# Four-quadrant placement of the small triangular-inverse matmuls in the chunk solve, with per-unit partition sides, a flipped copy of two factors and a joint TM/TT evacuation

A Trainium2 kernel in raw Bass, reviewed for correctness before it was run.

## The reference

~~~python
import math
import jax, jax.numpy as jnp
from jax import lax
import numpy as np
D_MODEL = 2048
BATCH = 1
SEQ = 256
DEPTH = 1
MIX_WIDTH = D_MODEL
RWKV_WIDTH = MIX_WIDTH // 2
RWKV_HEAD_DIM = 64
RWKV_HEADS = RWKV_WIDTH // RWKV_HEAD_DIM
DECAY_LORA = max(32, int(round(1.8 * RWKV_WIDTH ** 0.5 / 32)) * 32)
AAA_LORA = max(32, int(round(1.8 * RWKV_WIDTH ** 0.5 / 32)) * 32)
GATE_LORA = max(32, int(round(0.6 * RWKV_WIDTH ** 0.8 / 32)) * 32)
RWKV_COLS = 3 * RWKV_WIDTH + DECAY_LORA + AAA_LORA + GATE_LORA
DIFF_WIDTH = MIX_WIDTH - RWKV_WIDTH
DIFF_HEAD_DIM = 64
DIFF_V_DIM = 2 * DIFF_HEAD_DIM
DIFF_HEADS = DIFF_WIDTH // DIFF_V_DIM
DIFF_COLS = 3 * DIFF_WIDTH
IN_COLS = RWKV_COLS + DIFF_COLS
D_FF = 4 * D_MODEL
ROPE_THETA = 10000.0
Q_BLOCK = 128
LN_EPS = 1e-5
RWKV_GN_EPS = 64e-5
SUBLN_EPS = 1e-5
DEEPNORM_ALPHA = (2 * DEPTH) ** 0.25
DEEPNORM_BETA = (8 * DEPTH) ** -0.25
kernel_name = "hymba_rwkv7_diffattn_deepnorm"
def _layer_norm(x, gain, bias):
    xf = x.astype(jnp.float32)
    mean = xf.mean(-1, keepdims=True)
    var = jnp.square(xf - mean).mean(-1, keepdims=True)
    return ((xf - mean) * lax.rsqrt(var + LN_EPS) * gain + bias).astype(x.dtype)
def _token_shift(p):
    return jnp.pad(p, ((0, 0), (1, 0), (0, 0)))[:, :-1]
def _rwkv7_mixer(proj, mu, w0, w_up, a0, a_up, g_up, k_k, k_a, r_k, gn_gain, gn_bias):
    B, S, _ = proj.shape
    H, N = RWKV_HEADS, RWKV_HEAD_DIM
    p = proj.astype(jnp.float32)
    mixed = p + (_token_shift(p) - p) * mu
    splits = [RWKV_WIDTH, 2 * RWKV_WIDTH, 3 * RWKV_WIDTH,
              3 * RWKV_WIDTH + DECAY_LORA, 3 * RWKV_WIDTH + DECAY_LORA + AAA_LORA]
    r, k, v, w_d, a_d, g_d = jnp.split(mixed, splits, axis=-1)
    w = -jax.nn.softplus(-(w0 + jnp.tanh(w_d) @ w_up)) - 0.5
    decay = jnp.exp(-jnp.exp(w))
    a = jax.nn.sigmoid(a0 + a_d @ a_up)
    g = jax.nn.sigmoid(g_d) @ g_up
    heads = lambda t: t.reshape(B, S, H, N)
    kk = heads(k * k_k)
    kk = kk / jnp.maximum(jnp.sqrt(jnp.sum(jnp.square(kk), -1, keepdims=True)), 1e-12)
    k = k * (1.0 + (a - 1.0) * k_a)
    r_h, k_h, v_h, w_h, a_h = heads(r), heads(k), heads(v), heads(decay), heads(a)
    def step(state, inp):
        r_t, w_t, k_t, v_t, kk_t, a_t = inp
        sa = jnp.einsum('bhij,bhj->bhi', state, -kk_t)
        state = (state * w_t[..., None, :]
                 + sa[..., :, None] * (kk_t * a_t)[..., None, :]
                 + v_t[..., :, None] * k_t[..., None, :])
        return state, jnp.einsum('bhij,bhj->bhi', state, r_t)
    xs = tuple(jnp.moveaxis(t, 1, 0) for t in (r_h, w_h, k_h, v_h, kk, a_h))
    _, y = lax.scan(step, jnp.zeros((B, H, N, N), jnp.float32), xs)
    y = jnp.moveaxis(y, 0, 1)
    mean = y.mean(-1, keepdims=True)
    var = jnp.square(y - mean).mean(-1, keepdims=True)
    y = ((y - mean) * lax.rsqrt(var + RWKV_GN_EPS)).reshape(B, S, RWKV_WIDTH) * gn_gain + gn_bias
    bonus = (jnp.sum(r_h * k_h * r_k, -1, keepdims=True) * v_h).reshape(B, S, RWKV_WIDTH)
    return ((y + bonus) * g).astype(proj.dtype)
def _rotary_tables(positions):
    inv_freq = ROPE_THETA ** (-jnp.arange(0, DIFF_HEAD_DIM, 2, dtype=jnp.float32) / DIFF_HEAD_DIM)
    ang = positions.astype(jnp.float32)[..., None] * inv_freq
    return jnp.cos(ang)[:, :, None, None, :], jnp.sin(ang)[:, :, None, None, :]
def _apply_rotary(t, cos, sin):
    t1, t2 = jnp.split(t.astype(jnp.float32), 2, axis=-1)
    return jnp.concatenate([t1 * cos - t2 * sin, t2 * cos + t1 * sin], -1)
def _diff_attention(proj, cos, sin, lq1, lk1, lq2, lk2, subln_gain, lambda_init):
    B, S, _ = proj.shape
    H, d = DIFF_HEADS, DIFF_HEAD_DIM
    q, k, v = jnp.split(proj, [DIFF_WIDTH, 2 * DIFF_WIDTH], axis=-1)
    q = _apply_rotary(q.reshape(B, S, H, 2, d), cos, sin).transpose(0, 2, 3, 1, 4)
    k = _apply_rotary(k.reshape(B, S, H, 2, d), cos, sin).transpose(0, 2, 3, 1, 4)
    v = v.reshape(B, S, H, DIFF_V_DIM).transpose(0, 2, 1, 3).astype(jnp.float32)
    lam = (jnp.exp(jnp.sum(lq1.astype(jnp.float32) * lk1))
           - jnp.exp(jnp.sum(lq2.astype(jnp.float32) * lk2)) + lambda_init)
    scale = d ** -0.5
    key_pos = jnp.arange(S)
    def query_block(i):
        start = i * Q_BLOCK
        qb = lax.dynamic_slice_in_dim(q, start, Q_BLOCK, axis=3)
        s = jnp.einsum('bhcqd,bhckd->bhcqk', qb, k) * scale
        q_pos = start + jnp.arange(Q_BLOCK)
        s = jnp.where(key_pos[None, :] <= q_pos[:, None], s, -1e30)
        p = jax.nn.softmax(s, axis=-1)
        attn = p[:, :, 0] - lam * p[:, :, 1]
        return jnp.einsum('bhqk,bhkd->bhqd', attn, v)
    out = lax.map(query_block, jnp.arange(S // Q_BLOCK))
    out = out.transpose(1, 0, 3, 2, 4).reshape(B, S, H, DIFF_V_DIM)
    out = out * lax.rsqrt(jnp.square(out).mean(-1, keepdims=True) + SUBLN_EPS) * subln_gain
    out = out * (1.0 - lambda_init)
    return out.reshape(B, S, DIFF_WIDTH).astype(proj.dtype)
def setup_inputs(seed: int = 0) -> dict:
    key = jax.random.key(seed)
    ks = jax.random.split(key, 26)
    L = DEPTH
    def nrm(k, shape, scale):
        return jax.random.normal(k, shape, jnp.float32) * scale
    col_scale = np.ones((IN_COLS,), np.float32)
    col_scale[2 * RWKV_WIDTH:3 * RWKV_WIDTH] = DEEPNORM_BETA
    col_scale[RWKV_COLS + 2 * DIFF_WIDTH:] = DEEPNORM_BETA
    x = nrm(ks[0], (BATCH, SEQ, D_MODEL), 1.0)
    positions = jnp.tile(jnp.arange(SEQ, dtype=jnp.int32)[None, :], (BATCH, 1))
    w_in = nrm(ks[1], (L, D_MODEL, IN_COLS), D_MODEL ** -0.5) * jnp.asarray(col_scale)
    mu_shift = jax.random.uniform(ks[2], (L, RWKV_COLS), jnp.float32)
    rwkv_w0 = jax.random.uniform(ks[3], (L, RWKV_WIDTH), jnp.float32, -6.5, -1.5)
    rwkv_w_up = nrm(ks[4], (L, DECAY_LORA, RWKV_WIDTH), 0.5 * DECAY_LORA ** -0.5)
    rwkv_a0 = nrm(ks[5], (L, RWKV_WIDTH), 0.5)
    rwkv_a_up = nrm(ks[6], (L, AAA_LORA, RWKV_WIDTH), AAA_LORA ** -0.5)
    rwkv_g_up = nrm(ks[7], (L, GATE_LORA, RWKV_WIDTH), GATE_LORA ** -0.5)
    rwkv_k_k = 0.85 + nrm(ks[8], (L, RWKV_WIDTH), 0.05)
    rwkv_k_a = 1.0 + nrm(ks[9], (L, RWKV_WIDTH), 0.05)
    rwkv_r_k = nrm(ks[10], (L, RWKV_HEADS, RWKV_HEAD_DIM), 0.1)
    rwkv_gn_gain = 1.0 + nrm(ks[11], (L, RWKV_WIDTH), 0.05)
    rwkv_gn_bias = nrm(ks[12], (L, RWKV_WIDTH), 0.02)
    diff_lambda_q1 = nrm(ks[13], (L, DIFF_HEAD_DIM), 0.1)
    diff_lambda_k1 = nrm(ks[14], (L, DIFF_HEAD_DIM), 0.1)
    diff_lambda_q2 = nrm(ks[15], (L, DIFF_HEAD_DIM), 0.1)
    diff_lambda_k2 = nrm(ks[16], (L, DIFF_HEAD_DIM), 0.1)
    diff_subln_gain = 1.0 + nrm(ks[17], (L, DIFF_V_DIM), 0.05)
    w_out = nrm(ks[18], (L, MIX_WIDTH, D_MODEL), MIX_WIDTH ** -0.5 * DEEPNORM_BETA)
    ln1_gain = 1.0 + nrm(ks[19], (L, D_MODEL), 0.05)
    ln1_bias = nrm(ks[20], (L, D_MODEL), 0.02)
    w_ff1 = nrm(ks[21], (L, D_MODEL, D_FF), D_MODEL ** -0.5 * DEEPNORM_BETA)
    w_ff2 = nrm(ks[22], (L, D_FF, D_MODEL), D_FF ** -0.5 * DEEPNORM_BETA)
    ln2_gain = 1.0 + nrm(ks[23], (L, D_MODEL), 0.05)
    ln2_bias = nrm(ks[24], (L, D_MODEL), 0.02)
    return {
        'x': x, 'positions': positions, 'w_in': w_in, 'mu_shift': mu_shift,
        'rwkv_w0': rwkv_w0, 'rwkv_w_up': rwkv_w_up, 'rwkv_a0': rwkv_a0, 'rwkv_a_up': rwkv_a_up,
        'rwkv_g_up': rwkv_g_up, 'rwkv_k_k': rwkv_k_k, 'rwkv_k_a': rwkv_k_a, 'rwkv_r_k': rwkv_r_k,
        'rwkv_gn_gain': rwkv_gn_gain, 'rwkv_gn_bias': rwkv_gn_bias,
        'diff_lambda_q1': diff_lambda_q1, 'diff_lambda_k1': diff_lambda_k1,
        'diff_lambda_q2': diff_lambda_q2, 'diff_lambda_k2': diff_lambda_k2,
        'diff_subln_gain': diff_subln_gain, 'w_out': w_out,
        'ln1_gain': ln1_gain, 'ln1_bias': ln1_bias, 'w_ff1': w_ff1, 'w_ff2': w_ff2,
        'ln2_gain': ln2_gain, 'ln2_bias': ln2_bias,
    }
def reference(x, positions, w_in, mu_shift, rwkv_w0, rwkv_w_up, rwkv_a0, rwkv_a_up,
              rwkv_g_up, rwkv_k_k, rwkv_k_a, rwkv_r_k, rwkv_gn_gain, rwkv_gn_bias,
              diff_lambda_q1, diff_lambda_k1, diff_lambda_q2, diff_lambda_k2,
              diff_subln_gain, w_out, ln1_gain, ln1_bias, w_ff1, w_ff2, ln2_gain, ln2_bias):
    cos, sin = _rotary_tables(positions)
    for l in range(DEPTH):
        lambda_init = 0.8 - 0.6 * math.exp(-0.3 * l)
        proj = x @ w_in[l]
        y_rwkv = _rwkv7_mixer(proj[..., :RWKV_COLS], mu_shift[l], rwkv_w0[l], rwkv_w_up[l],
                              rwkv_a0[l], rwkv_a_up[l], rwkv_g_up[l], rwkv_k_k[l], rwkv_k_a[l],
                              rwkv_r_k[l], rwkv_gn_gain[l], rwkv_gn_bias[l])
        y_diff = _diff_attention(proj[..., RWKV_COLS:], cos, sin, diff_lambda_q1[l],
                                 diff_lambda_k1[l], diff_lambda_q2[l], diff_lambda_k2[l],
                                 diff_subln_gain[l], lambda_init)
        mix = jnp.concatenate([y_rwkv, y_diff], axis=-1) @ w_out[l]
        x = _layer_norm(DEEPNORM_ALPHA * x + mix, ln1_gain[l], ln1_bias[l])
        h = jnp.square(jax.nn.relu(x @ w_ff1[l])) @ w_ff2[l]
        x = _layer_norm(DEEPNORM_ALPHA * x + h, ln2_gain[l], ln2_bias[l])
    return x
_drawn_inputs = setup_inputs
def setup_inputs(seed=0):
    import zlib
    import numpy as np
    out = dict(_drawn_inputs(seed))
    spreads = {}
    factors = {'rwkv_w_up': 8.0,
     'rwkv_k_k': 29.387,
     'rwkv_k_a': 5.435,
     'rwkv_gn_gain': 6.133,
     'rwkv_gn_bias': 28.647,
     'diff_lambda_q1': 3.738,
     'diff_lambda_k1': 5.661,
     'diff_lambda_q2': 3.682,
     'diff_lambda_k2': 5.097,
     'diff_subln_gain': 4.336,
     'ln1_bias': 2.854,
     'ln2_bias': 2.838}
    for name, (base, spread) in spreads.items():
        noise = np.random.default_rng([zlib.crc32(name.encode()), seed]).standard_normal(out[name].shape)
        drawn = base * np.exp(spread * noise) if base else spread * noise
        out[name] = __import__('jax').numpy.asarray(drawn.astype(out[name].dtype))
    for name, factor in factors.items():
        out[name] = (out[name] * factor).astype(out[name].dtype)
    return out
~~~

## The kernel before

This version passed the check below.

Parts that the change does not touch are left out, as marked.

~~~python
import math
from contextlib import ExitStack
import numpy as np
import concourse.bass as bass
from concourse import mybir
ALU = mybir.AluOpType
ACT = mybir.ActivationFunctionType
F32 = mybir.dt.float32
F32R = mybir.dt.float32r
I32 = mybir.dt.int32
AX_X = mybir.AxisListType.X
P = 128
D = 2048
S = 256
TT_ = S // P
DFF = 4 * D
RW = D // 2
HD = 64
NB = RW // P
DH = 8
KT = D // P
C = 64
NC = S // C
LORA_W, LORA_A, LORA_G = 64, 64, 160
RCOLS = 3 * RW + LORA_W + LORA_A + LORA_G
ALPHA = 2.0 ** 0.25
LAMBDA_INIT = 0.8 - 0.6 * math.exp(-0.3 * 0)
LN_EPS, GN_EPS, SUB_EPS = 1e-5, 64e-5, 1e-5
DECAY = math.exp(-0.5)
NEG = -1e30
UNITS = 32
SLAB = 2048
G_LORA, N_LORA = 0, 3
G_MIX = G_LORA + N_LORA
N_RKV, N_QK = 3 * RW // 256, 8
N_MIX = N_RKV + N_QK
G_QK = G_MIX + 2 * N_RKV
G_VD = G_MIX + 2 * N_MIX
G_OUT = G_VD + 8
# ... lines 40 to 42 left out
G_END = G_FF2 + DFF // P
NST, NHL = 4, 2
V_MU, V_KK, V_KA, V_RK, V_A0, V_GG, V_GB, V_SG, V_INVF, V_SIGN, V_GNEPS, V_SUBEPS, V_LNEPS = (
    0, 27, 35, 43, 51, 59, 67, 75, 76, 77, 78, 79, 80)
V_IN = 81
V_OMMU, V_OMKA, V_G08 = 81, 108, 116
V_ALL = 120
C_SU, C_IU, C_ID, C_BD = 0, P, 2 * P, 3 * P
C_CSU, C_CIU, C_CID = 4 * P, 4 * P + C, 4 * P + 2 * C
C_SMALL = 4 * P + 3 * C
N_LEV = 7
C_LEV = C_SMALL
C_ATT = C_LEV + N_LEV * C
C_SUMW = C_ATT + 384
C_SEL = C_SUMW + 48
C_ALL = C_SEL + 2 * NB * P
# ... lines 59 to 89 left out
def build(nc, t):
    ctx = ExitStack()
    with ctx:
        BASE, SL_BYTES = 16512, 8192
        SMALL = BASE + 25 * SL_BYTES
        def at(name, slot, shape, dtype=F32, byte=0):
            return nc.alloc_sbuf_tensor_at(name, shape, dtype, offset=BASE + slot * SL_BYTES + byte)
        def small(name, col, shape, dtype=F32):
            return nc.alloc_sbuf_tensor_at(name, shape, dtype, offset=SMALL + 4 * col)
        def sem(name):
            return ctx.enter_context(nc.semaphore(name))
# ... lines 101 to 107 left out
        wup = at("wup", 12, [65, RW])
        aup = at("aup", 12, [P, RW], byte=4096)
        sig = at("sig", 13, [P, TT_, RW])
        kr = at("kr", 14, [P, NB, TT_, 2, P])
# ... lines 112 to 118 left out
        cosb = at("cosb", 24, [P, S])
        sinb = at("sinb", 24, [P, S], byte=1024)
        angt = [at(f"angt{i}", 24, [P, S], byte=2048 + 1024 * i) for i in range(3)]
        posi = at("posi", 24, [P, S], I32, byte=5120)
        rot = at("rot", 12, [P, 2, S])
        sqt = at("sqt", 13, [P, 2, S])
        inv = at("inv", 13, [P, 2, S], byte=2048)
        rkt_ = at("rkt_", 13, [P, 2, S], byte=4096)
        yt = at("yt", 13, [P, NB, S])
        oshi = [at("oshi0", 16, [P, NB, S], F32R), at("oshi1", 14, [P, NB, S], F32R)]
        oslo = [at("oslo0", 17, [P, NB, S], F32R), at("oslo1", 15, [P, NB, S], F32R)]
        gate_s = at("gate_s", 8, [P, NB, S])
        amask = at("amask", 12, [P, 3 * P], byte=2048)
        lamv = at("lamv", 12, [P, 4, HD], byte=3584)
        lamt = at("lamt", 12, [P, 2, HD], byte=4608)
        sm = at("sm", 13, [P, 2, 3 * P])
        pr = at("pr", 13, [P, 2, 3 * P], byte=3072)
        att = at("att", 13, [P, 3 * P], byte=6144)
        attT = [at(f"attT{h}", 16, [P, 3 * P], byte=1536 * h) for h in range(5)]
        attT += [at(f"attT{h}", 12, [P, 3 * P], byte=5120 + 1536 * (h - 5)) for h in (5, 6)]
        attT += [at("attT7", 22, [P, 3 * P])]
        otok = at("otok", 23, [P, TT_, RW])
        osq = [at(f"osq{a}", 22, [P, 4, P], byte=2048 + 2048 * a) for a in range(TT_)]
        osum = small("osum", 888, [P, TT_, DH])
        levc = at("levc", 13, [P, N_LEV, C], byte=6144)
        ATs = [at("AT01", 24, [P, UNITS // 2, C], byte=2048), at("AT23", 13, [P, UNITS // 2, C])]
        TM = at("TM", 16, [P, UNITS, C])
        TT = at("TT", 18, [P, UNITS, C])
        XM = [at("XM0", 24, [P, 8, C], byte=6144), at("XM1", 12, [P, 8, C], byte=5120)]
        kbt = at("kbt", 8, [P, UNITS, C])
        vtm = at("vtm", 9, [P, NB, TT_, P])
        btm = at("btm", 10, [P, NB, TT_, P])
        ktm = at("ktm", 24, [P, NB, TT_, P])
        z1 = at("z1", 22, [P, NB, TT_, P])
        um = at("um", 23, [P, NB, TT_, P])
        kttm = at("kttm", 11, [P, NB, TT_, P])
        pm = at("pm", 20, [P, UNITS, C])
        mt = [None, at("mt1", 11, [P, NB, C]), at("mt2", 11, [P, NB, C], byte=2048)]
        st = [None] + [at(f"st{c}", 8, [P, NB, C], byte=2048 * (c - 1)) for c in range(1, NC)]
        rbt = at("rbt", 12, [P, UNITS, C])
        rkt = at("rkt", 13, [P, UNITS, C])
        sel16 = at("sel16", 21, [2 * NB, NB, P])
        ginv = at("ginv", 21, [2 * NB, S], byte=4096)
        sumg = at("sumg", 21, [P, 32], byte=5120)
        yf = at("yf", 20, [P, NB, S])
        gup = at("gup", 10, [P, 2, RW])
        gsq = at("gsq", 24, [P, NB, S])
        xres = at("xres", 22, [P, TT_, D])
# ... lines 167 to 179 left out
        hs = small("hs", 888, [P, 2, S])
        shi = [at(f"shi{i}", 24, [P, 2, S], F32R, byte=2048 * i) for i in range(2)]
        slo = [at(f"slo{i}", 24, [P, 2, S], F32R, byte=4096 + 2048 * i) for i in range(2)]
        gam = small("gam", 1912, [P, NB, NC])
        mx = small("mx", 1944, [P, 2, 4])
# ... lines 185 to 190 left out
        ps = ctx.enter_context(nc.psum_tensor("ps", [P, 8, 512], F32))
# ... lines 192 to 207 left out
        s_sq, s_ss, s_nrm = sem("kk_squares"), sem("kk_sums"), sem("kk_norms")
        s_ew = sem("elementwise_step")
        s_rk, s_bon, s_kk, s_pl = sem("bonus_terms"), sem("bonus_sums"), sem("kk_ready"), sem("pool_step")
        s_bonv = sem("bonus_ready")
        s_vdc = sem("v_copied")
        s_lamd = sem("lambda_step")
        s_lame = sem("lambda_exps")
        s_sc, s_smd, s_exp, s_at, s_atc, s_o, s_oc = (
            sem("scores_ready"), sem("masked_scores_ready"), sem("probs_ready"), sem("attention_transposed"),
            sem("attention_T_copied"), sem("four_heads_out"), sem("four_heads_copied"))
        s_attn, s_attd = sem("attention_ready"), sem("attention_step")
        s_osum, s_osd, s_orc, s_on, s_ot = (
            sem("head_square_sums"), sem("head_roots"), sem("head_inverses"), sem("heads_normalised"),
            sem("heads_turned"))
        s_ohi, s_olo = [sem("diff_hi_ready"), sem("rwkv_hi_ready")], [sem("diff_lo_ready"), sem("rwkv_lo_ready")]
        s_init = [sem("eyes_loaded_first_groups"), sem("eyes_loaded_second_groups")]
        s_px, s_xm, s_ptx, s_upd = ([sem(f"{name}_stream{i}") for i in range(2)] for name in (
            "level_x", "level_x_masked", "level_products", "level_done"))
        s_rdx, s_rdm = sem("read_out_products"), sem("read_out_masked")
        s_tr, s_trc = sem("transposed"), sem("transposed_copied")
        s_kb, s_kbm, s_z1p, s_z1 = sem("kb_products"), sem("kb_masked"), sem("z1_products"), sem("z1_ready")
        s_trd = sem("transposed_copied_vector")
        s_pp, s_pc, s_up, s_uc = sem("p_products"), sem("p_copied"), sem("u_products"), sem("u_ready")
        s_mt, s_mtd, s_rp, s_rd = sem("step_products"), sem("step_ready"), sem("read_products"), sem("read_ready")
        s_w, s_ms, s_st, s_yp = sem("state_inputs"), sem("state_products"), sem("state_ready"), sem("y_first_products")
        s_y, s_yc = sem("y_products"), sem("y_copied")
        s_sumg, s_sel16, s_ginv, s_bc = (
            sem("norm_windows_loaded"), sem("norm_rows_loaded"), sem("gn_inverses"), sem("gn_spread"))
        s_gs = sem("gate_copied")
        s_mean, s_cen, s_gsq, s_var, s_sd, s_gn, s_gate, s_yg = (
            sem("gn_means"), sem("gn_centred"), sem("gn_squares"), sem("gn_vars"), sem("gn_roots"),
            sem("gn_step"), sem("gate_ready"), sem("rwkv_out_ready"))
        s_ahi, s_alo = sem("moving_hi_ready"), sem("moving_lo_ready")
        s_row, s_ln, s_std, s_rs, s_nrmq, s_nrmd, s_gq, s_lnd, s_lnp, s_lnk = (
            sem("row_sums_ready"), sem("ln_moments"), sem("ln_roots"), sem("ln_scales"), sem("ln_normalised"), sem("ln_normalised_vector"),
            sem("ln_gained"), sem("ln_done_vector"), sem("ln_done_pool"), sem("ln_chain"))
        s_pg = sem("ln_gained_pool")
# ... lines 245 to 257 left out
        SU, IU, ID = cst[:, C_SU:C_SU + P], cst[:, C_IU:C_IU + P], cst[:, C_ID:C_ID + P]
        BD = cst[:, C_BD:C_BD + P]
        CSU, CIU, CID = (cst[:, o:o + C] for o in (C_CSU, C_CIU, C_CID))
        M1, M1T = levc[:, 0, :], levc[:, 6, :]
        def mask(ap):
            return ap.bitcast(I32)
        def banks(a, n=2, lo=0, hi=512):
            return ps[:, a:a + n, lo:hi]
        def unit(b, hp, a):
            return (b // 2) * 8 + hp * 4 + (b % 2) * 2 + a
        def chunk_rows(c):
            return slice(C * c, C * c + C)
        def chunk_cols(a, c):
            return slice(P * a + C * c, P * a + C * c + C)
        STREAM = ((0, 2), (1, 3))
        FIRST_SLAB = (1, 8)
        def solve_at(q):
            for turn, q0 in enumerate(FIRST_SLAB):
                if q == q0:
                    return turn, 0
                if q0 + 2 <= q < q0 + 7:
                    return turn, q - q0 - 1
            return None
        def turn_bank(h):
            return 4 + h % 2
        HALF = D // 2
        LAST_PAIR = DFF // P - 2
        def out_bank(a, q):
            return (6, 4, 2, 0)[q] + a
        TURN_BANK = (0, 2, 0, 2, 0, 0, 0, 4)
        READ_BANK = (2, 4, 4, 2)
        HEAD_BANK = (2, 3, 6, 7)
        WIDE = range(G_OUT + 11, G_FF1 + 2)
        def buf(g):
            return g % (4 if g in WIDE else NHL)
        def ff1_bank(k):
            return 2 - 2 * k
        def at_group(s):
            return ATs[s // 2][:, 8 * (s % 2):8 * (s % 2) + 8, :]
        def group(x, s):
            return x[:, 8 * s:8 * s + 8, :]
        def hr(hp):
# ... lines 300 to 305 left out
        def _(sp):
            def slab(n, k, src):
                if not (isinstance(n, int) and n < NST):
                    sp.wait_ge(s_lo, n - (NST - 1))
                sp.dma_start(stage[k % NST][:, :], src).then_inc(s_stage[k % NST], 16)
# ... lines 311 to 336 left out
            def eyes(n):
                half = slice(16 * n, 16 * n + 16)
                sp.wait_ge(s_pl, 8 * n + 8)
                for dst in (ATs[n][:, :, :], TM[:, half, :], TT[:, half, :]):
                    sp.dma_start(dst, t["eyes"][:, 0:16 * C].rearrange("p (u q) -> p u q", q=C)).then_inc(s_init[n], 16)
            slabs(4, 2, 6, t["w_in"][4:, :, :])
# ... lines 343 to 379 left out
        def _(pe):
            def mm(out, lhsT, rhs, start=True, stop=True):
                return pe.matmul(out, lhsT, rhs, start=start, stop=stop, skip_group_check=True)
            def halves_ready(g):
                pe.wait_ge(s_hi, g + 1)
                pe.wait_ge(s_lo, g + 1)
            def both(bank, w, cols, k):
                mm(ps[:, bank, :], whi[w][:, cols], acts[:, k, :, :].rearrange("p h q -> p (h q)"), start=(k == 0),
                   stop=False)
                return mm(ps[:, bank, 0:S], wlo[w][:, cols], acthi[:, k, :], start=False, stop=(k == KT - 1))
            def pairs(b0, g, k0):
                for s in range(2):
                    halves_ready(g + s)
# ... lines 393 to 395 left out
                    last.then_inc(s_used, 1)
            def chunk(b0, g, k0, width=256, slabs=2, ready=None):
                kts = SLAB // width
                for s in range(slabs):
                    w = (k0 + s) % NHL
                    halves_ready(g + s)
                    for j in range(kts):
# ... lines 403 to 405 left out
                        for fb in range(width // P):
                            acc = ps[:, b0 + fb, 0:S]
                            cols = slice(j * width + fb * P, j * width + fb * P + P)
                            mm(acc, whi[w][:, cols], acthi[:, k, :], start=(k == 0), stop=False)
# ... lines 410 to 436 left out
            for n in range(2 * NB):
                b, bk = n % NB, 4 + n % 4
                if n < 4:
                    pe.wait_ge(s_sig, n + 1)
                else:
                    pe.wait_ge(s_itemd, n - 3)
                if n < NB:
                    mm(ps[:, bk, 0:S], aup[64:128, P * b:P * b + P], wa[64:128, :]).then_inc(s_item, 1)
                else:
                    for a in range(TT_):
                        last = mm(ps[:, bk, 256 * a:256 * a + 256], sig[:, a, P * b:P * b + P],
                                  cst[:, C_SU:C_SU + 2 * P])
                    last.then_inc(s_item, 1)
            for j in range(NB // 2):
                for c in range(3):
# ... lines 452 to 457 left out
                    if c == 2:
                        pe.wait_ge(s_rk, j + 1)
                        mm(ps[:, 6 + j % 2, :], BD, rkt_[:, :, :]).then_inc(s_bon, 1)
            def pairs_by_head(s, bk, left, right):
                for side, (lhs, rhs) in enumerate((left, right)):
                    for j in range(4):
                        b, a, o = 2 * s + j // 2, j % 2, 256 * side + C * j
                        for c in range(2):
                            for hp in range(2):
                                last = mm(ps[chunk_rows(c), bk + hp, o:o + C], lhs(hp, b, a, c), rhs(hp, b, a, c))
                return last
            def tb(hp, b, a, c):
                return bt[hr(hp), b, chunk_cols(a, c)]
            def tki(hp, b, a, c):
                return ki[hr(hp), b, chunk_cols(a, c)]
            def tk(hp, b, a, c):
                return kr[hr(hp), b, a, 0, chunk_rows(c)]
            def tr(hp, b, a, c):
                return kr[hr(hp), b, a, 1, chunk_rows(c)]
            def halves_of(bk, a0, b0):
                for c0 in range(2):
                    for j in range(4):
                        for c, jj, bank in ((c0, j, bk), (1 - c0, 4 + j, bk + 1)):
                            rows_ = chunk_rows(c)
                            last = mm(ps[chunk_rows(1 - c), bank, C * j:C * j + C], a0[rows_, jj, :], b0[rows_, jj, :])
                return last
            def level_x(st, turn, lev):
                s, bk = STREAM[st][turn], 4 + 2 * st
                if lev == 0:
                    if turn == 0:
                        pe.wait_ge((s_nrm, s_bonv)[st], NB // 2)
                    else:
                        pe.wait_ge(s_upd[st], 5)
                    pe.wait_ge(s_pl, 4 * s + 4)
                    last = pairs_by_head(s, bk, (tk, tb), (tb, tk))
                else:
                    if lev == 1:
                        pe.wait_ge(s_xm[st], 6 * turn + 1)
                    else:
                        pe.wait_ge(s_upd[st], 5 * turn + lev - 1)
                    last = halves_of(bk, at_group(s), group(TM, s))
                last.then_inc(s_px[st], 1)
            def level_t(st, turn, lev):
                s, bk = STREAM[st][turn], 4 + 2 * st
                xm, tt = XM[st], group(TT, s)
                pe.wait_ge(s_xm[st], 6 * turn + lev + 1)
                if lev == 5:
                    last = halves_of(bk, xm, tt)
                else:
                    for j in range(8):
                        for r, out, bank, a0, b0 in ((0, 1, 0, tt, xm), (1, 0, 0, tt, xm), (0, 0, 1, xm, tt), (1, 1, 1, xm, tt)):
                            rows_ = chunk_rows(r)
                            last = mm(ps[chunk_rows(out), bk + bank, C * j:C * j + C], a0[rows_, j, :], b0[rows_, j, :])
                last.then_inc(s_ptx[st], 1)
            for q in range(2 * N_QK):
                m, g, s = N_RKV + q // 2, G_QK + q, q % 2
                if s == 0:
                    pe.wait_ge(s_free, m + 1)
                halves_ready(g)
                work = solve_at(q)
                for j in range(8):
                    if work and j in (1, 3):
                        level_x(j // 2, *work)
                    if work and work[1] and j in (5, 7):
                        level_t(j // 2 - 2, *work)
                    k = 8 * s + j
                    for fb in range(2):
                        last = both(2 * (m % 2) + fb, g % NHL, slice(256 * j + fb * P, 256 * j + fb * P + P), k)
                last.then_inc(s_used, 1)
            def scores(h):
                pe.wait_ge(s_rotd, DH // 2 + h // 2 + 1)
                if h == 0:
                    pe.wait_ge(s_upd[1], 10)
                else:
                    pe.wait_ge(s_smd, h)
                for a in range(TT_):
# ... lines 534 to 538 left out
            def turn_weights(h):
                pe.wait_ge(s_attn, h + 1)
                if h >= 2:
                    pe.wait_ge(s_atc, h - 1)
                else:
                    pe.wait_ge(s_upd[0], 10)
                for j in range(3):
                    last = pe.transpose(ps[:, turn_bank(h), P * j:P * j + P], att[:, P * j:P * j + P], ID)
                last.then_inc(s_at, 1)
            def mix_values(i):
                pe.wait_ge(s_atc, 4 * i + 4)
                pe.wait_ge(s_vdc, 2 * i + 2)
                if i == 0:
                    pe.wait_ge(s_smd, DH)
                else:
                    pe.wait_ge(s_oc, 1)
                for h in range(4 * i, 4 * i + 4):
# ... lines 556 to 580 left out
            TURNED_SRC = (lambda b, a: kr[:, b, a, 0, :], lambda b, a: krv[:, 2 * NB + b, tok(a)],
                          lambda b, a: bt[:, b, tok(a)], lambda b, a: ki[:, b, tok(a)])
            def turned(i, bk):
                for k in range(2):
                    for b2 in range(2):
# ... lines 586 to 590 left out
            def turned_read(i):
                pe.wait_ge(s_trc, i + 1)
                pe.wait_ge(s_trd, i + 1)
            def read_out(s, bk):
                pairs_by_head(s, bk, (tb, tr), (tki, tr)).then_inc(s_rdx, 1)
            def heads_turned(p):
                pe.wait_ge(s_on, p // 2 + 1)
# ... lines 598 to 706 left out
            STATE_BANK = (3, 0, 1)
# ... lines 708 to 867 left out
            for g in range(G_OUT + 6, G_FF1 - 2):
                out_rows(g, range(4), by_tile=(g - G_OUT) in (9, 11, 13))
            def turn(a, G):
                pe.wait_ge((s_nrmq, s_nrmd)[G % 2], 2 * a + G // 2 + 1)
                if a:
# ... lines 873 to 876 left out
                last.then_inc(s_xt, 1)
            def both_of_tile(bank, w, cols, k, a):
                out = ps[:, bank, :].rearrange("p (h q) -> p h q", h=2)[:, :, tok(a)]
                mm(out, whi[w][:, cols], acts[:, k, :, tok(a)], start=(k == 0), stop=False)
# ... lines 881 to 913 left out
            NG = DFF // P // 4
# ... lines 915 to 948 left out
        def _(act):
            def A(out, in_, func, **kw):
                return act.activation(out, in_, func, **kw)
            def hi(g, k0):
                act.wait_ge(s_stage[k0 % NST], (g - k0) * 4 + 16 * (k0 // NST + 1))
                if not (isinstance(g, int) and g < 2):
                    act.wait_ge(s_used, g - 1)
                A(whi[k0 % NHL][:, :], stage[k0 % NST][:, :], ACT.Copy).then_inc(s_hi, 1)
            def hi_wide(g):
                act.wait_ge(s_stage[g % NST], 16 * (g // NST + 1))
                if g - 4 > G_OUT + 8:
                    act.wait_ge(s_used, g - 3)
                A(whi[buf(g)][:, :], stage[g % NST][:, :], ACT.Copy).then_inc(s_hi, 1)
            def split(src, g, n, h):
                act.wait_ge(s_used, g - 1)
                A(shi[h][:, :, :], src, ACT.Copy).then_inc(s_ahi, 1)
            def x_hi(j):
                act.wait_ge(s_x[j], 16)
                A(acthi[:, 4 * j:4 * j + 4, :], xstage[:, 4 * j:4 * j + 4, :], ACT.Copy).then_inc(s_xhi, 1)
            x_hi(0)
            hi(0, 0)
# ... lines 970 to 974 left out
            act.wait_ge(s_used, 2)
            A(wa[:, :], ps[:, 0, 0:S], ACT.Copy, scale=col(V_OMMU, 24))
            A(sg[0][:, :], ps[:, 1, 0:S], ACT.Copy, scale=col(V_OMMU, 25)).then_inc(s_mix, 1)
            hi(3, 3)
            act.wait_ge(s_free, 1)
            A(wt[0:64, :], wa[0:64, :], ACT.Tanh).then_inc(s_lora, 1)
            act.wait_ge(s_used, 3)
            A(sg[1][:, :], ps[:, 2, 0:S], ACT.Copy, scale=col(V_OMMU, 26)).then_inc(s_mix, 1)
            A(sg[0][:, :], sg[0][:, :], ACT.Sigmoid).then_inc(s_lora, 1)
            act.wait_ge(s_free, 2)
# ... lines 985 to 988 left out
            for n in range(2 * NB):
                b, bk = n % NB, 4 + n % 4
                if n == NB:
                    hi(G_MIX + 1, G_MIX + 1)
                act.wait_ge(s_item, n + 1)
                if n < NB:
                    A(bt[:, b, :], ps[:, bk, 0:S], ACT.Sigmoid, bias=col(V_A0, b)).then_inc(s_itemd, 1)
                else:
                    A(kr[:, b, :, :, :].rearrange("p a e q -> p (a e q)"), ps[:, bk, :], ACT.Exp, scale=-DECAY)
                    A(e2[:, b, :].rearrange("p (a q) -> p a q", a=TT_),
                      ps[:, bk, :].rearrange("p (a e q) -> p a e q", a=TT_, e=2)[:, :, 1, :],
                      ACT.Exp, scale=DECAY).then_inc(s_itemd, 1)
            act.wait_ge(s_ang, 9)
            A(sinb[:, :], angt[0][:, :], ACT.Sin).then_inc(s_sin, 1)
            A(cosb[:, :], angt[2][:, :], ACT.Sin).then_inc(s_sin, 1)
            def low_copied(m):
                act.wait_ge(s_used, G_MIX + 2 * m + 2)
                act.wait_ge(s_free, m + 2)
                A(hs[:, :, :], banks(2 * (m % 2), 2, S, 2 * S), ACT.Copy).then_inc(s_plow, 1)
            for j in range(NB // 2):
                for c in range(3):
# ... lines 1010 to 1021 left out
                    hi(g + 3, g + 3)
                    act.wait_ge(s_psum, m + 1)
                    for fb in range(2):
                        blk = NB * c + 2 * j + fb
                        last = A(krv[:, blk, :], hs[:, fb, :], ACT.Copy, scale=col(V_OMMU, blk))
                    last.then_inc(s_mix, 1)
            def rot_copied(n):
                act.wait_ge(s_psum, N_RKV + n + 1)
                if n:
                    act.wait_ge(s_rotd, n)
                for j in range(4):
                    o, s = 32 * j, 32 * (j ^ 1)
                    last = A(rot[o:o + 32, :, :], hs[s:s + 32, :, :], ACT.Copy)
                last.then_inc(s_rotc, 1)
            def level_done(st, turn, lev):
                s, bk = STREAM[st][turn], 4 + 2 * st
                act.wait_ge(s_ptx[st], 5 * turn + lev)
                if lev < 5:
                    A(group(TM, s).rearrange("p u q -> p (u q)"), ps[:, bk, :], ACT.Copy)
                    A(group(TT, s).rearrange("p u q -> p (u q)"), ps[:, bk + 1, :], ACT.Copy).then_inc(s_upd[st], 1)
                else:
                    A(group(TT, s).rearrange("p (k u) q -> p k (u q)", k=2), banks(bk, 2, 0, 256), ACT.Copy
                      ).then_inc(s_upd[st], 1)
            for q in range(1, 2 * N_QK):
                if q % 2 == 0:
                    low_copied(N_RKV + q // 2 - 1)
                hi(G_QK + q + 1, G_QK + q + 1)
                if q % 2 == 0:
                    rot_copied(q // 2 - 1)
                work = solve_at(q)
                if work and work[1]:
                    level_done(0, *work)
                    level_done(1, *work)
            low_copied(N_MIX - 1)
            hi(G_VD + 1, G_VD + 1)
            rot_copied(N_QK - 1)
            def probs(h):
                act.wait_ge(s_smd, h + 1)
# ... lines 1060 to 1068 left out
            def weights_turned(h):
                act.wait_ge(s_at, h + 1)
                A(attT[h][:, :], ps[:, turn_bank(h), 0:3 * P], ACT.Copy).then_inc(s_atc, 1)
            def values_mixed(i):
                act.wait_ge(s_o, i + 1)
                for a in range(TT_):
                    A(otok[:, a, 512 * i:512 * i + 512], ps[:, 6 + a, :], ACT.Copy)
                    last = A(osq[a][:, :, :].rearrange("p h q -> p (h q)"), ps[:, 6 + a, :], ACT.Square)
                last.then_inc(s_oc, 1)
# ... lines 1078 to 1081 left out
            def heads_hi(p):
                act.wait_ge(s_ot, p + 1)
                A(oshi[0][:, 2 * p:2 * p + 2, :].rearrange("p h q -> p (h q)"), ps[:, HEAD_BANK[p], :], ACT.Copy,
                  scale=col(V_G08)).then_inc(s_ohi[0], 1)
            def values_copied(m):
                act.wait_ge(s_used, G_VD + 4 * m + 4)
                act.wait_ge(s_rotd, N_QK)
                for a in range(TT_):
                    A(vd[:, a, 512 * m:512 * m + 512], ps[:, 2 * m + a, :], ACT.Copy).then_inc(s_vdc, 1)
            act.wait_ge(s_lamd, 2)
            A(lam[:, 0:2], lam[:, 0:2], ACT.Exp).then_inc(s_lame, 1)
# ... lines 1093 to 1102 left out
            def turned(i):
                act.wait_ge(s_tr, 2 * i + 1)
                A((kttm, vtm, btm, ktm)[i // 2][:, 4 * (i % 2):4 * (i % 2) + 2, :, :].rearrange("p b a q -> p (b a q)"),
                  ps[:, TURN_BANK[i], :], ACT.Copy).then_inc(s_trc, 1)
            turned(0)
            values_copied(1)
# ... lines 1109 to 1131 left out
            for g in range(4):
                if g % 2 == 0:
                    act.wait_ge(s_z1p, g // 2 + 1)
                A(z1[:, 2 * g:2 * g + 2, :, :].rearrange("p b a q -> p (b a q)"), ps[:, 4 * (g // 2) + g % 2, :],
                  ACT.Copy).then_inc(s_z1, 1)
            p_copied(2)
            p_copied(3)
            hi(G_OUT + 1, G_OUT + 1)
            for g in range(4):
                act.wait_ge(s_up, g + 1)
                A(um[:, 2 * g:2 * g + 2, :, :].rearrange("p b a q -> p (b a q)"), ps[:, 4 * (g // 2) + g % 2, :],
                  ACT.Copy).then_inc(s_uc, 1)
            def copied(g):
                act.wait_ge(s_y, 2 * (g // 2) + 2)
                A(yf[:, 2 * g:2 * g + 2, :].rearrange("p b (a c q) -> p c (b a) q", a=TT_, c=2),
                  banks((4, 2)[g // 2], 2, 256 * (g % 2), 256 * (g % 2) + 256).rearrange("p c (u q) -> p c u q", q=C),
                  ACT.Copy).then_inc(s_yc, 1)
            def squared(g):
                act.wait_ge(s_cen, g + 1)
                A(gsq[:, 2 * g:2 * g + 2, :], yf[:, 2 * g:2 * g + 2, :], ACT.Square).then_inc(s_gsq, 1)
            def gate_copied(g):
                act.wait_ge(s_gate, g + 1)
                A(gate_s[:, 2 * g:2 * g + 2, :].rearrange("p b q -> p (b q)"), ps[:, 2, :], ACT.Copy).then_inc(s_gs, 1)
            def rwkv_hi(g):
                act.wait_ge(s_yg, g + 1)
                A(oshi[1][:, 2 * g:2 * g + 2, :], yt[:, 2 * g:2 * g + 2, :], ACT.Copy).then_inc(s_ohi[1], 1)
            hi(G_OUT + 2, G_OUT + 2)
            copied(0)
# ... lines 1160 to 1188 left out
            def x1_hi(a, G):
                act.wait_ge(s_x1f, 16 * a + 4 * G + 4)
                ks = slice(4 * G, 4 * G + 4)
                A(acthi[:, ks, tok(a)], x1f[:, ks, tok(a)], ACT.Copy).then_inc(s_x1h, 1)
            for a in range(TT_):
                root(0, a)
# ... lines 1195 to 1201 left out
            def ff1(i, k, last=False):
# ... lines 1203 to 1207 left out
                act.wait_ge(s_used, i * 4 + (k0 + 2))
                A(hid[:, bass.ds(i * 4 + 2 * k, 2), :], ps[:, b0:b0 + 2, S:2 * S], ACT.Copy).then_inc(s_low, 1)
            for k in range(2):
                ff1(0, k)
# ... lines 1212 to 1214 left out
            for k in range(2):
                if k == 1:
                    act.wait_ge(s_ff, 1)
                    A(shi[0][:, :, :], hid[:, 0:2, :], ACT.Copy).then_inc(s_ahi, 1)
                ff1(N_FF1 // 2 - 1, k, k == 1)
            NG = DFF // P // 4
# ... lines 1221 to 1230 left out
            for n in range(LAST_PAIR - 2, LAST_PAIR + 2):
                g = G_FF2 + n
                if n == LAST_PAIR + 1:
                    act.wait_ge(s_stage[g % NST], 16 * (g // NST + 1))
                    A(whi_end[:, :], stage[g % NST][:, :], ACT.Copy).then_inc(s_hi, 1)
                else:
                    hi(g, g)
# ... lines 1238 to 1249 left out
        def _(dve):
# ... lines 1251 to 1286 left out
            MAGIC = 1.5 * 2 ** 23
# ... lines 1288 to 1323 left out
            def halves_added(m):
                dve.wait_ge(s_plow, m + 1)
                TTn(hs[:, :, :], banks(2 * (m % 2), 2, 0, S), hs[:, :, :], ALU.add).then_inc(s_psum, 1)
            for j in range(NB // 2):
                two = slice(2 * j, 2 * j + 2)
                K, R, E = krv[:, two, :], krv[:, NB + 2 * j:NB + 2 * j + 2, :], 5 * j
# ... lines 1330 to 1360 left out
                        blk = NB * c + 2 * j + fb
                        out = krv[:, blk, 1:S]
                        last = STT(out, hs[:, fb, 0:S - 1], col(V_MU, blk), out, ALU.mult, ALU.add)
                    last.then_inc(s_free, 1)
            bonus_and_kk(NB // 2 - 1)
            def over8(ap):
                return ap.unsqueeze(1).unsqueeze(1).broadcast_to([P, 2, 4, C])
            def by_head(x):
                return x.rearrange("p (h u) q -> p h u q", h=2)
            def sides(bk):
                return (banks(bk, 2, o, o + 256).rearrange("p h (u q) -> p h u q", q=C) for o in (0, 256))
            def level_x(st, turn, lev):
                s, bk = STREAM[st][turn], 4 + 2 * st
                ab, bb = sides(bk)
                dve.wait_ge(s_px[st], 6 * turn + lev + 1)
                if lev == 0:
                    if st == 0:
                        dve.wait_ge(s_init[turn], 48)
                    dve.copy_predicated(by_head(at_group(s)), mask(over8(CSU)), bb)
                    dve.copy_predicated(by_head(group(TM, s)), mask(over8(M1)), ab)
                    for c in range(2):
                        rows_, out = chunk_rows(c), chunk_rows(1 - c)
                        last = dve.copy_predicated(by_head(group(TT, s))[out], mask(over8(M1T)[out]), bb[rows_])
                    last.then_inc(s_xm[st], 1)
                else:
                    TTn(by_head(XM[st]), ab, over8(levc[:, lev, :]), ALU.mult).then_inc(s_xm[st], 1)
            def rotary(n):
                dve.wait_ge(s_rotc, n + 1)
                out = qk[:, 2 * n:2 * n + 2, :]
                TTn(out, hs[:, :, :], over(cosb[:, :], 2), ALU.mult).then_inc(s_free, 1)
                TTn(rot[:, :, :], rot[:, :, :], over(sinb[:, :], 2), ALU.mult).then_inc(s_rotm, 1)
                dve.wait_ge(s_rotm, n + 1)
                dve.wait_ge(s_free, 2 + N_RKV + n + 1)
                TTn(out, out, rot[:, :, :], ALU.add).then_inc(s_rotd, 1)
            dve.wait_ge(s_levc, 16)
            for q in range(1, 2 * N_QK):
                work = solve_at(q)
                if q % 2 == 0:
                    halves_added(N_RKV + q // 2 - 1)
                if work and work[1]:
                    level_x(0, *work)
                lo(G_QK + q + 1, G_QK + q + 1)
                if work and not work[1]:
                    level_x(0, *work)
                if work:
# ... lines 1406 to 1466 left out
            def read_out(s):
                ab, bb = sides(READ_BANK[s])
                dve.wait_ge(s_rdx, s + 1)
                TTn(by_head(group(rbt, s)), ab, over8(CIU), ALU.mult)
                TTn(by_head(group(rkt, s)), bb, over8(CIU), ALU.mult).then_inc(s_rdm, 1)
            def head_sums(i):
                dve.wait_ge(s_oc, i + 1)
# ... lines 1474 to 1606 left out
            FIRST_SWEEP = ((0, 0), (0, 1), (1, 0), (1, 1))
# ... lines 1608 to 1641 left out
            def ff1(i, k, last=False):
# ... lines 1643 to 1651 left out
                h2 = hid[:, bass.ds(i * 4 + 2 * k, 2), :]
                TTn(h2, ps[:, b0:b0 + 2, 0:S], h2, ALU.add).then_inc(s_sum, 1)
                dve.wait_ge(s_sum, i * 2 + (k + 1))
                STT(h2, h2, 0.0, h2, ALU.max, ALU.mult).then_inc(s_ff, 1)
# ... lines 1656 to 1664 left out
            NG = DFF // P // 4
# ... lines 1666 to 1712 left out
        def _(pool):
            PT = pool.tensor_tensor
            with pool.Fori(0, NB // 2) as j:
# ... lines 1716 to 1719 left out
                pool.wait_ge(s_kk, j + 1)
                PT(bb, bb, kk, ALU.mult).then_inc(s_pl, 1)
                PT(kt, kt, kk.rearrange("p b (a q) -> p b a q", a=TT_), ALU.mult).then_inc(s_pl, 1)
                pool.wait_ge(s_pl, j * 4 + 2)
                PT(bb, bb, e, ALU.mult).then_inc(s_pl, 1)
                PT(kb_, kb_, e, ALU.mult).then_inc(s_pl, 1)
            for a in range(TT_):
# ... lines 1727 to 1742 left out
OUT_SHAPE = (1, S, D)
def layout(inputs):
    a = {k: np.asarray(v) for k, v in inputs.items()}
    w_in = a["w_in"][0]
    def cut(w, c0, width, slabs):
        piece = w[:, c0:c0 + width].reshape(slabs, KT // slabs, P, width)
        return piece.transpose(0, 2, 1, 3).reshape(slabs, P, -1)
# ... lines 1750 to 1759 left out
    vecs = np.concatenate([
# ... lines 1761 to 1765 left out
        np.tile(inv_freq, 4).reshape(P, 1).astype(np.float32),
        np.tile(np.repeat(np.array([-1.0, 1.0], np.float32), 32), 2).reshape(P, 1),
# ... lines 1768 to 1779 left out
    out = {
# ... lines 1781 to 1783 left out
        "w_ff2": sweeps(a["w_ff2"][0]), "vecs": vecs, "eyes": np.tile(np.eye(C, dtype=np.float32), (2, UNITS)), "ln1_cols": ln1_cols, "consts": shape_constants(),
# ... lines 1785 to 1789 left out
def kernel(**inputs):
# ... lines 1791 to 1794 left out
    t = {n: nc.dram_tensor(n, a.shape, mybir.dt.from_np(a.dtype), kind="ExternalInput").ap()
         for n, a in arrays.items()}
    t["out"] = nc.dram_tensor("out", (S, D), F32, kind="ExternalOutput").ap()
# ... lines 1798 to 1801 left out
~~~

## The change

The chunk solve multiplies 64x64 blocks, each of which occupies a quarter of the tensor array. The change picks, per unit, which partition half holds the inverse, its transpose and the masked product, so that consecutive matmuls fall on four different row/column tiles while each PSUM bank half is fed from one row tile. Units 4 and 5 swap halves at each level and take their left factor from a flipped copy `AF` on odd swaps. The level results are regrouped over the two banks and evacuated by two ScalarE copies through a view that spans `TM` and `TT`.

~~~diff
--- before.py
+++ after.py
@@ -143,9 +143,11 @@
         levc = at("levc", 13, [P, N_LEV, C], byte=6144)
         ATs = [at("AT01", 24, [P, UNITS // 2, C], byte=2048), at("AT23", 13, [P, UNITS // 2, C])]
         TM = at("TM", 16, [P, UNITS, C])
         TT = at("TT", 18, [P, UNITS, C])
+        TM_TT = at("TM_TT", 16, [P, 4, UNITS * C])[:, 0::2, :][:, 0:2, :]
         XM = [at("XM0", 24, [P, 8, C], byte=6144), at("XM1", 12, [P, 8, C], byte=5120)]
+        AF = [at(f"AF{i}", 12, [P, 2, C], byte=7168 + 512 * i) for i in range(2)]
         kbt = at("kbt", 8, [P, UNITS, C])
         vtm = at("vtm", 9, [P, NB, TT_, P])
         btm = at("btm", 10, [P, NB, TT_, P])
         ktm = at("ktm", 24, [P, NB, TT_, P])
@@ -222,8 +224,9 @@
         s_ohi, s_olo = [sem("diff_hi_ready"), sem("rwkv_hi_ready")], [sem("diff_lo_ready"), sem("rwkv_lo_ready")]
         s_init = [sem("eyes_loaded_first_groups"), sem("eyes_loaded_second_groups")]
         s_px, s_xm, s_ptx, s_upd = ([sem(f"{name}_stream{i}") for i in range(2)] for name in (
             "level_x", "level_x_masked", "level_products", "level_done"))
+        s_ax = sem("level_factors_ready")
         s_rdx, s_rdm = sem("read_out_products"), sem("read_out_masked")
         s_tr, s_trc = sem("transposed"), sem("transposed_copied")
         s_kb, s_kbm, s_z1p, s_z1 = sem("kb_products"), sem("kb_masked"), sem("z1_products"), sem("z1_ready")
         s_trd = sem("transposed_copied_vector")
@@ -277,8 +280,12 @@
                     return turn, 0
                 if q0 + 2 <= q < q0 + 7:
                     return turn, q - q0 - 1
             return None
+        def side_a(u, c, lev):
+            return c ^ (lev - 1) % 2 if u in (4, 5) else c
+        def side_s(u, c, lev):
+            return 1 - c if u < 4 else side_a(u, c, lev)
         def turn_bank(h):
             return 4 + h % 2
         HALF = D // 2
         LAST_PAIR = DFF // P - 2
@@ -473,14 +480,45 @@
             def tk(hp, b, a, c):
                 return kr[hr(hp), b, a, 0, chunk_rows(c)]
             def tr(hp, b, a, c):
                 return kr[hr(hp), b, a, 1, chunk_rows(c)]
-            def halves_of(bk, a0, b0):
-                for c0 in range(2):
-                    for j in range(4):
-                        for c, jj, bank in ((c0, j, bk), (1 - c0, 4 + j, bk + 1)):
-                            rows_ = chunk_rows(c)
-                            last = mm(ps[chunk_rows(1 - c), bank, C * j:C * j + C], a0[rows_, jj, :], b0[rows_, jj, :])
+            SQUARES = [[(u, c) for c in range(2) for u in (j, 4 + j)] for j in range(4)]
+            def x_products(st, s, bk, lev):
+                a0, b0 = at_group(s), group(TM, s)
+                for square in SQUARES:
+                    for u, c in square:
+                        a = side_a(u, c, lev)
+                        left = a0[chunk_rows(a), u, :] if a == c else AF[st][chunk_rows(a), u - 4, :]
+                        last = mm(ps[chunk_rows(side_s(u, c, lev)), bk + u // 4, C * (u % 4):C * (u % 4) + C], left,
+                                  b0[chunk_rows(a), u, :])
+                return last
+            def last_products(st, s, bk):
+                xm, tt = XM[st], group(TT, s)
+                for square in SQUARES:
+                    for u, c in square:
+                        rows_ = chunk_rows(side_s(u, c, 5))
+                        last = mm(ps[chunk_rows(c), bk + u // 4, C * (u % 4):C * (u % 4) + C], xm[rows_, u, :], tt[rows_, u, :])
+                return last
+            def t_products(st, s, bk, lev):
+                xm, tt = XM[st], group(TT, s)
+                def inverse(u, r):
+                    rows_, out = chunk_rows(r), chunk_rows(1 - r if u < 6 else r)
+                    o = C * u if u < 6 else C * (u - 2)
+                    return mm(ps[out, bk + u // 6, o:o + C], tt[rows_, u, :], xm[rows_, u, :])
+                def transposed(u, r):
+                    rows_, out = chunk_rows(r), chunk_rows(1 - r if u in (4, 5) else r)
+                    o = C * u if u < 4 else C * (u + 2) if u < 6 else C * u
+                    return mm(ps[out, bk + (u not in (4, 5)), o:o + C], xm[rows_, u, :], tt[rows_, u, :])
+                for u in range(4):
+                    inverse(u, 0)
+                    inverse(u, 1)
+                    transposed(u, 0)
+                    last = transposed(u, 1)
+                for u in (4, 5):
+                    for what in (inverse, transposed):
+                        for v in (u, u + 2):
+                            for r in range(2):
+                                last = what(v, r)
                 return last
             def level_x(st, turn, lev):
                 s, bk = STREAM[st][turn], 4 + 2 * st
                 if lev == 0:
@@ -494,21 +532,14 @@
                     if lev == 1:
                         pe.wait_ge(s_xm[st], 6 * turn + 1)
                     else:
                         pe.wait_ge(s_upd[st], 5 * turn + lev - 1)
-                    last = halves_of(bk, at_group(s), group(TM, s))
+                    last = x_products(st, s, bk, lev)
                 last.then_inc(s_px[st], 1)
             def level_t(st, turn, lev):
                 s, bk = STREAM[st][turn], 4 + 2 * st
-                xm, tt = XM[st], group(TT, s)
                 pe.wait_ge(s_xm[st], 6 * turn + lev + 1)
-                if lev == 5:
-                    last = halves_of(bk, xm, tt)
-                else:
-                    for j in range(8):
-                        for r, out, bank, a0, b0 in ((0, 1, 0, tt, xm), (1, 0, 0, tt, xm), (0, 0, 1, xm, tt), (1, 1, 1, xm, tt)):
-                            rows_ = chunk_rows(r)
-                            last = mm(ps[chunk_rows(out), bk + bank, C * j:C * j + C], a0[rows_, j, :], b0[rows_, j, :])
+                last = last_products(st, s, bk) if lev == 5 else t_products(st, s, bk, lev)
                 last.then_inc(s_ptx[st], 1)
             for q in range(2 * N_QK):
                 m, g, s = N_RKV + q // 2, G_QK + q, q % 2
                 if s == 0:
@@ -1036,10 +1067,12 @@
             def level_done(st, turn, lev):
                 s, bk = STREAM[st][turn], 4 + 2 * st
                 act.wait_ge(s_ptx[st], 5 * turn + lev)
                 if lev < 5:
-                    A(group(TM, s).rearrange("p u q -> p (u q)"), ps[:, bk, :], ACT.Copy)
-                    A(group(TT, s).rearrange("p u q -> p (u q)"), ps[:, bk + 1, :], ACT.Copy).then_inc(s_upd[st], 1)
+                    o = 8 * C * s
+                    A(TM_TT[:, :, o:o + 256], banks(bk, 2, 0, 256), ACT.Copy)
+                    A(TM_TT[:, :, o + 256:o + 512].rearrange("p t (k q) -> p k t q", k=2),
+                      banks(bk, 2, 256, 512).rearrange("p k (t q) -> p k t q", t=2), ACT.Copy).then_inc(s_upd[st], 1)
                 else:
                     A(group(TT, s).rearrange("p (k u) q -> p k (u q)", k=2), banks(bk, 2, 0, 256), ACT.Copy
                       ).then_inc(s_upd[st], 1)
             for q in range(1, 2 * N_QK):
@@ -1375,13 +1408,18 @@
                 dve.wait_ge(s_px[st], 6 * turn + lev + 1)
                 if lev == 0:
                     if st == 0:
                         dve.wait_ge(s_init[turn], 48)
-                    dve.copy_predicated(by_head(at_group(s)), mask(over8(CSU)), bb)
+                    tt = by_head(group(TT, s))
+                    dve.copy_predicated(by_head(at_group(s)), mask(over8(CSU)), bb).then_inc(s_ax, 1)
                     dve.copy_predicated(by_head(group(TM, s)), mask(over8(M1)), ab)
+                    dve.copy_predicated(tt[:, 1], mask(over8(M1T)[:, 1]), bb[:, 1])
                     for c in range(2):
                         rows_, out = chunk_rows(c), chunk_rows(1 - c)
-                        last = dve.copy_predicated(by_head(group(TT, s))[out], mask(over8(M1T)[out]), bb[rows_])
+                        dve.copy_predicated(tt[out, 0], mask(over8(M1T)[out, 0]), bb[rows_, 0])
+                    dve.wait_ge(s_ax, 2 * turn + st + 1)
+                    for c in range(2):
+                        last = dve.tensor_copy(AF[st][chunk_rows(1 - c), :, :], at_group(s)[chunk_rows(c), 4:6, :])
                     last.then_inc(s_xm[st], 1)
                 else:
                     TTn(by_head(XM[st]), ab, over8(levc[:, lev, :]), ALU.mult).then_inc(s_xm[st], 1)
             def rotary(n):
~~~

## The check

The check is the build for the chip, then a run in the instruction-level simulator with its race detector on. The run must end, and the outputs must be finite and agree with the reference within bounds. The ways it can end:

A. it passes
B. a data race: two accesses to the same memory (SBUF, PSUM or DRAM) that nothing orders, a PSUM bank conflict among them
C. a semaphore race: a wait that different increments can meet, or an increment or clear that is not ordered with a wait and can change what the wait sees
D. deadlock or hang: instructions wait on each other for ever, whether the build finds the cycle, the simulator stops, or the run times out
E. NaN or inf turns up in an output or on the way
F. wrong values: finite, but they differ from the reference by more than the check allows
G. a read of memory that was never written or still holds another tile's data, or an access out of bounds
H. the build refuses the kernel: no space, an operand or instruction that the hardware rules do not allow, or a check of the builder such as low-precision accumulation
I. the chip stops the program with an error

## The review, before the run

**Sides per unit.** This is the riskiest part.
- `c ^ (lev - 1) % 2` parses as `c ^ ((lev-1)%2)`. Units 4 and 5 therefore sit on c, 1-c, c, 1-c, c for levels 1 to 5.
- Units 0–3 keep TM on c, with XM and TT on 1-c. Units 6 and 7 keep everything on c.
- Level 0 matches this. `tt[:, 1]` is written unflipped for units 4–7, and `tt[out, 0]` from `bb[rows_, 0]` is flipped for units 0–3.
- In `t_products`, `inverse` sends r to 1-r for u<6. That returns units 0–3 to natural and swaps 4 and 5. `transposed` swaps only 4 and 5. `inverse` agrees with `side_a` and `transposed` with `side_s` at lev+1.
- At level 5 units 4 and 5 have swapped four times and are back on c. `last_products` reads `side_s(u, c, 5)` and writes row half c, so the final TT is natural, as later stages expect.
- Both matmul operands always use the same row half.

**Masks.** The old code applied `levc` and `M1T` to flipped data and `M1` to natural data. Each chunk met one half's mask and both chunks need the same pattern, so both halves must hold the same pattern.

**PSUM columns against the evacuation.**
- Bank bk holds TM 0–3, TM 4–5 (256–383) and TT 4–5 (384–511).
- Bank bk+1 holds TT 0–3, TM 6–7 (256–383) and TT 6–7 (384–511).
- The first copy maps bank to t. The second maps bank to k and the column half to t, which matches `"p t (k q) -> p k t q"`.
- All 512 columns and both halves are written, so nothing unwritten is read.

**Row tiles in one bank.** Bank bk always gets row r to output 1-r. Bank bk+1 always gets r to r. This holds in `x_products`, `t_products` and `last_products`. No two row tiles meet in one bank and quadrant, the collision that the Trainium skill's PSUM page warns of.

**`TM_TT` view.** Four 8192-byte rows start at slot 16, so rows 0 and 2 are slots 16 and 18, exactly TM and TT. The second slice `[:, 0:2, :]` changes nothing. The stride skips slot 17. Only a detector that used bounding ranges would object, and other strided, interleaved accesses already passed.

**`AF` storage.**
- The two tensors cover bytes 7168–8192 of slot 12. XM1 ends at 7168, and rot, amask, lamv and lamt lie below 5120.
- `aup` overlaps. Its PE reads precede the `s_px` increment that DVE waits for.
- `attT6` (6656–8192) overlaps. ACT writes it after `s_at`, which PE raises after its last `AF` read.
- `rbt` is written later still, after `s_rdx`.

**`AF` ordering.**
- The copy reads AT written by the same engine, with a wait between. `s_ax` goes 1, 2, 3, 4 in order (turn 0, stream 0), (0,1), (1,0), (1,1), and the wait is `2 * turn + st + 1`.
- The stream-1 call is in elided lines, but the surrounding order puts it second.
- PE sees `AF` through the level-1 wait on `s_xm`, now attached to the last `tensor_copy`.
- The turn-1 overwrite waits for `s_px[st]` at 7, after all turn-0 reads.
- Both halves of `AF` are written, and `u - 4` is used only for 4 and 5.

**Counts.** `s_px` and `s_xm` each still rise once per level, and `s_ptx` and `s_upd` once per level from level 1 on. Their waits are unchanged. ACT still overwrites TM and TT only after `s_ptx`, and the next X waits for `s_upd`.

**Shapes.** `tt[:, 1]`, `over8(M1T)[:, 1]` and `bb[:, 1]` are all [128, 4, 64]. ScalarE patterns have at most three free dimensions. Copies between partition halves were already in use.

**Numerics.** The same products run at the same precision.

**Least trusted place.** The `TM_TT` alias deserves the least trust, both for its stepped slice at build time and for how the race detector treats a strided write across slot 17. The `AF` overlay in slot 12 comes next, because some allocations are elided.

A 88%, B 4%, C 1%, D 1%, E 1%, F 2%, G 1%, H 2%, I 0%.

Forecast: A

## The result

The version read memory that it had not written, or went out of bounds.

~~~text
RuntimeError: Attempt to read data for sbuf tensor TM_110 (id: 67) accessed memory that's potentially conflicting with
  - TM_TT_112 (line 96, 
~~~

## The repair

A later version passed the same check. Against the failing version:

~~~diff
--- before.py
+++ after.py
@@ -136,21 +136,20 @@
         att = at("att", 13, [P, 3 * P], byte=6144)
         attT = [at(f"attT{h}", 16, [P, 3 * P], byte=1536 * h) for h in range(5)]
         attT += [at(f"attT{h}", 12, [P, 3 * P], byte=5120 + 1536 * (h - 5)) for h in (5, 6)]
         attT += [at("attT7", 22, [P, 3 * P])]
         otok = at("otok", 23, [P, TT_, RW])
         osq = [at(f"osq{a}", 22, [P, 4, P], byte=2048 + 2048 * a) for a in range(TT_)]
         osum = small("osum", 888, [P, TT_, DH])
         levc = at("levc", 13, [P, N_LEV, C], byte=6144)
         ATs = [at("AT01", 24, [P, UNITS // 2, C], byte=2048), at("AT23", 13, [P, UNITS // 2, C])]
-        TM = at("TM", 16, [P, UNITS, C])
-        TT = at("TT", 18, [P, UNITS, C])
-        TM_TT = at("TM_TT", 16, [P, 4, UNITS * C])[:, 0::2, :][:, 0:2, :]
+        TM_TT = at("TM_TT", 16, [P, 2, 2, UNITS * C])[:, :, 0, :]
+        TM, TT = (TM_TT[:, i, :].rearrange("p (u q) -> p u q", q=C) for i in range(2))
         XM = [at("XM0", 24, [P, 8, C], byte=6144), at("XM1", 12, [P, 8, C], byte=5120)]
         AF = [at(f"AF{i}", 12, [P, 2, C], byte=7168 + 512 * i) for i in range(2)]
         kbt = at("kbt", 8, [P, UNITS, C])
         vtm = at("vtm", 9, [P, NB, TT_, P])
         btm = at("btm", 10, [P, NB, TT_, P])
         ktm = at("ktm", 24, [P, NB, TT_, P])
         z1 = at("z1", 22, [P, NB, TT_, P])
         um = at("um", 23, [P, NB, TT_, P])
         kttm = at("kttm", 11, [P, NB, TT_, P])
~~~

## Why

**The fault.** The change gave the same bytes two allocations, then wrote through one and read through the other.

- `TM = at("TM", 16, ...)` and `TT = at("TT", 18, ...)` remained separate allocations at slots 16 and 18.
- `TM_TT = at("TM_TT", 16, [P, 4, UNITS * C])[:, 0::2, :][:, 0:2, :]` added a third allocation over slots 16 to 19. One row is 32 × 64 × 4 = 8192 bytes, which is one slot. Rows 0 and 2 are therefore the bytes of `TM` and `TT`.

The addresses are right. However, the simulator records which allocation owns written bytes and refuses most reads of them through another.

**Order of events.**

1. The `eyes` DMAs and the level-0 `copy_predicated` calls write `TM` and `TT` under their own names. The level-1 products read them under those names.
2. `level_done` for levels 1 to 4 now evacuates with `A(TM_TT[:, :, o:o + 256], ...)` and a second copy into `TM_TT`. From then on those bytes belong to `TM_TT`.
3. At the next level, `x_products` takes `a0, b0 = at_group(s), group(TM, s)` and reads the same bytes through `TM`.

By `solve_at`, turn 0 does level 1 at q = 3 and level 2 at q = 4. Tracked byte by byte, the first such read in program order is stream 0's level-2 `x_products`, after `pe.wait_ge(s_upd[st], 5 * turn + lev - 1)`, a wait for 1.

This fits the message, which says a read for `TM_110` met memory conflicting with `TM_TT_112`. Its "line 96" is the `return nc.alloc_sbuf_tensor_at(...)` inside `at`, counting from the "lines 59 to 89 left out" mark. It therefore names the place of allocation. `t_products` would read `TT` in the same forbidden way. `TM` comes first because the level's x-products precede its t-products.

Overlap alone was not the fault. The version before also overlaid tensors, for example `oshi0` and `TM` at slot 16, and passed. Where that version's write and read of an overlaid tensor are both printed, the tensor is written under its own name before it is read.

**The repair.** `TM_TT = at("TM_TT", 16, [P, 2, 2, UNITS * C])[:, :, 0, :]` becomes the only allocation of the three. `TM, TT = (TM_TT[:, i, :].rearrange(...) for i in range(2))` makes the old names views of it. The DMAs, `copy_predicated`, ScalarE copies and matmuls now all refer to one tensor, so no read crosses from one owner to another.

Index 0 or 1 of the first free dimension with 0 of the second gives slots 16 and 18 again. No address, wait or instruction order changes. The repair removes a misdeclared alias that the checker rejects; it corrects no ordering and moves no data.

Changing the `0::2` and `0:2` slicing to a 4-D shape only respells the same view. The stride across slot 17 is also kept and passes, so the stride was not the objection. The matmul placement, `AF`, `s_ax` and the evacuation layout are untouched by the repair and passed with it.

**Not settled.** The message is cut off. It does not give the failing instruction, the byte range or any further conflicting tensors. A rule coarser than bytes could have met an earlier read.

## On a chip

Probably only the checker objects. The Trainium skill's page "SBUF — State Buffer" describes an operand as a start address with steps and counts, so allocation names do not reach the engines; by the code the two names give the same bytes, and `s_upd` orders the ScalarE write before the PE read. No run on a chip is shown.

## The review in hindsight

The review named the `TM_TT` alias as the least trusted place but gave G only 1% and forecast A.

The gap is in the step on the view: "rows 0 and 2 are slots 16 and 18, exactly TM and TT" is true, but the review stopped there, as if equal addresses made a write through `TM_TT` count as a write for a read through `TM`. The suspicion was then spent on the stepped slice and on "a strided write across slot 17"; the version that passes respells the slice as the same view and keeps the strided write.

The simulator's rule, that most reads of bytes still belonging to another tensor are refused, applied directly. Asking for each buffer under which allocation it is written and under which it is read would have shown the mismatch: `A(TM_TT[:, :, o:o + 256], ...)` in `level_done` against `group(TM, s)` in `x_products`. The review checked the `AF` overlay for bytes, order and indices, but did not ask the question there either. `AF` is safe on this point as well, because it is both written and read as `AF`.

The review's conclusions on sides, PSUM columns and semaphore counts agree with the repaired version, which keeps all of that code and passes.

## What to carry to other kernels

When a change adds a wider tensor over existing ones so that one instruction can write several, check the allocation behind every write and every read, and not only the addresses. This simulator accepts overlaid allocations that take turns, but it refuses most reads through one allocation of bytes last written through another. Allocate the wide tensor once and make the narrow names views of it; addresses and order can then stay as they were.
